# A change to a kernel

A Trainium2 kernel in raw Bass. Each change is traced through the code before it is run; then its result is given, and at the end why.

## The inputs

From the reference program:

~~~python
D_MODEL = 1024
BATCH = 1
SEQ = 1024
DEPTH = 1
DEC_BATCH = 8
DEC_SEQ = 1
PAST_LEN = 8192
PAGE_SIZE = 128
F32 = jnp.float32
EPS = 1e-6
CHUNK = 64
H_GLA = 6
DK_GLA = 32
DV_GLA = 64
GLA_RANK = 16
GLA_TAU = 16.0
H_DN = 6
DK_DN = 64
DV_DN = 64
CONV_W = 4
CONV_DIM = H_DN * (2 * DK_DN + DV_DN)
H_HG = 4
DK_HG = 64
DV_HG = 64
MIX = H_GLA * DV_GLA + H_DN * DV_DN + H_HG * DV_HG
IN_SIZES = (H_GLA * DK_GLA, H_GLA * DK_GLA, H_GLA * DV_GLA, GLA_RANK, H_GLA * DV_GLA,
            CONV_DIM, H_DN, H_DN, H_DN * DV_DN,
            H_HG * DK_HG, H_HG * DK_HG, H_HG * DV_HG, H_HG * DV_HG)
IN_COLS = 2 * H_GLA * DK_GLA + 2 * H_GLA * DV_GLA + GLA_RANK + CONV_DIM + 2 * H_DN + H_DN * DV_DN + 2 * H_HG * DK_HG + 2 * H_HG * DV_HG
N_GROUPS = 4
EXP_PER_GROUP = 8
N_EXPERTS = N_GROUPS * EXP_PER_GROUP
TOP_K = 2
D_FF_EXPERT = 256
kernel_name = 'hybrid_gla_gdn_hgrn2_hmoe_step'
~~~

The reference program's inputs, by name, type and shape:

~~~text
x_prompt: float32 [1, 1024, 1024]
x_sample: float32 [8, 1, 1024]
state_gla: float32 [1, 8, 6, 32, 64]
state_dn: float32 [1, 8, 6, 64, 64]
state_conv: float32 [1, 8, 3, 1152]
state_hgrn: float32 [1, 8, 4, 64, 64]
norm1_g: float32 [1, 1024]
w_in: float32 [1, 1024, 3740]
gla_wa2: float32 [1, 16, 192]
gla_ba: float32 [1, 192]
gla_norm_g: float32 [1, 64]
dn_conv_w: float32 [1, 4, 1152]
dn_a_log: float32 [1, 6]
dn_dt_bias: float32 [1, 6]
dn_norm_g: float32 [1, 64]
hg_lb_logits: float32 [1, 256]
hg_norm_g: float32 [1, 64]
w_out: float32 [1, 1024, 1024]
norm2_g: float32 [1, 1024]
router_g_w: float32 [1, 1024, 4]
router_g_b: float32 [1, 4]
router_e_w: float32 [1, 1024, 32]
router_e_b: float32 [1, 32]
exp_w1: float32 [1, 32, 1024, 256]
exp_w3: float32 [1, 32, 1024, 256]
exp_w2: float32 [1, 32, 256, 1024]
final_norm_g: float32 [1024]
~~~

## The kernel

This version passes the check below. Parts that the changes do not touch are left out, as marked.

~~~python
from contextlib import ExitStack
import math
import concourse.bass as bass
from concourse import mybir
ALU = mybir.AluOpType
ACT = mybir.ActivationFunctionType
AX = mybir.AxisListType.X
F32 = mybir.dt.float32
I32 = mybir.dt.int32
P = 128
D = 1024
KC = D // P
SEQ = 1024
NT = SEQ // P
NS = 8
NTT = NT + 1
EPS = 1e-6
H_GLA, DK_GLA, DV = 6, 32, 64
H_DN, DK_DN = 6, 64
H_HG, DK_HG = 4, 64
CONV = H_DN * 3 * 64
CT = CONV // P
IN_COLS = 3740
N_EXP, N_GRP, EPG, FF = 32, 4, 8, 256
LEVELS = 7
TS, NB, AT_ONCE, PACK = 32, 7, 4, 4096
N4, N3, N2 = 8, 12, 12
SEQUENCE = "HHHLHLMMLLMLL"
def place_experts():
    quads, first, second, rank_of = [], {}, {}, []
    ranks = {"H": 0, "M": N4, "L": N4 + N3}
    def rows(*parts):
        q, at = len(quads), 0
# ... lines 34 to 55 left out
EARLY = NTT - 1
# ... lines 57 to 59 left out
TAB = 96
# ... lines 61 to 73 left out
WIDE, RING = 256, 4
# ... lines 75 to 78 left out
ROW_LEN = 3404 + TOK
# ... lines 80 to 83 left out
DT_HEADS = [[0, 1, 2, 3], [4, 5], [6, 7], [8, 9]]
# ... lines 85 to 126 left out
C_ONES, C_NST, C_IOTA = C_SUF + P, C_SUF + 2 * P, C_SUF + 3 * P
# ... lines 128 to 133 left out
NCONST = C_DST + 2 * NTT
# ... lines 135 to 137 left out
def wait_earlier(eng, sem, tile, back, per=1, n=None):
    n = per if n is None else n
    if isinstance(tile, int):
        if tile >= back:
            eng.wait_ge(sem, (tile - back) * per + n)
    else:
        eng.wait_ge(sem, tile * per + (n - back * per))
def slot_of(t):
    return SLOT_TILE.index(t)
def pieces(ap, *sizes):
    ends = running(sizes)
    return [ap[:, e - n:e] for e, n in zip(ends, sizes)]
def running(sizes):
    return [sum(sizes[:n + 1]) for n in range(len(sizes))]
def spread(ap, n, dim=2):
    return ap.unsqueeze(dim).to_broadcast([P] + list(ap.shape[1:dim]) + [n] + list(ap.shape[dim:]))
def t3(ap, k):
    return ap.rearrange("p (t k) -> p t k", k=k)
PICK = (4, 8, 8, 8, 8, 1, 1)
# ... lines 157 to 165 left out
    tt = v.tensor_tensor
# ... lines 167 to 173 left out
    tt = v.tensor_tensor
# ... lines 175 to 192 left out
COLUMNS = 8
def addresses(v, then, n, pos, parts, columns, addr_i, place_i, place, late=None):
    tt, ts, stt = v.tensor_tensor, v.tensor_scalar, v.scalar_tensor_tensor
    far, over, addr, step_up, past, idx, more, shift = pieces(columns, *[n] * COLUMNS)
    if late is None:
        first, second, cap32, ovb = pieces(parts, *[n] * 4)
    else:
        first, second, behind, cap32, ovb, n_early = pieces(parts, *[n] * 6)
# ... lines 201 to 222 left out
class stage_semaphores:
    def __init__(self, nc):
        self.nc, self.made = nc, []
    def __enter__(self):
        return self
    def semaphore(self, name):
        self.made.append(self.nc.alloc_semaphore(name=name))
        return self.made[-1]
    def __exit__(self, kind, value, trace):
        if kind is None:
# ... lines 233 to 238 stand in the diff
        psum = ctx.enter_context(nc.psum_tensor("psum", [P, 8 * 512], F32))
        bank = [psum[:, 512 * n:512 * n + 512] for n in range(8)]
        x2_d = nc.dram_tensor("x2_d", (NT * P + NS, D), F32, kind="Internal").ap()
        h2_d = nc.dram_tensor("h2_d", (NT * P + NS, D), F32, kind="Internal").ap()
        rows_d = nc.dram_tensor("rows_d", (NS, ROW_LEN), F32, kind="Internal").ap()
        y2_d = nc.dram_tensor("y2_d", (2 * (NT * P + NS), D), F32, kind="Internal").ap()
        so_d = nc.dram_tensor("so_d", (NS, D), F32, kind="Internal").ap()
        used = [0]
        def take(n):
            used[0] += n
            assert used[0] <= 53200, used[0]
            return arena[:, used[0] - n:used[0]]
        const = take(NCONST)
        lg = take(NTT * 36)
# ... lines 253 to 267 stand in the diff
    m32, m64 = const[:, C_M32:C_M32 + 2 * P], const[:, C_M64:C_M64 + P]
    suf = const[:, C_SUF:C_SUF + P]
    ones = const[:, C_ONES:C_ONES + P]
    nstrict = const[:, C_NST:C_NST + P]
    lower = [masks[:, n * 64:(n + 1) * 64] for n in range(LEVELS - 1)]
    upper_b = [masks[:, (LEVELS - 1 + n) * 64:(LEVELS + n) * 64] for n in range(LEVELS - 1)]
# ... lines 274 to 291 left out
    val = [take(640) for _ in range(2)]
# ... lines 293 to 298 left out
    cv, ce = take(CONV), take(CONV)
# ... lines 300 to 306 left out
    gt, gtm, gti, nm, atd = take(768), take(768), take(768), take(768), take(768)
    T, U_b, U, gl = take(384), take(384), take(768), take(768)
# ... lines 309 to 313 left out
    kdg = take(448)
    att, att_b = take(1280), take(640)
    E = [take(1024) for _ in range(2)]
    zq = [take(832) for _ in range(2)]
    zk = [take(832) for _ in range(2)]
# ... lines 319 to 325 left out
    st1, st2, st_s, gate_s, so, ng_s = take(4), take(4), take(4), take(64), take(64), take(64)
    r = take(384)
    alT = r[:, 0:P]
    vn, oc, x2 = take(384), take(D), take(D)
    s_lin, s_dn = take(640), take(384)
    sso, rso, oT_s = take(16), take(16), take(64)
    s_spare = take(544)
    oT, h2T, sq2 = E[0], E[1], ce
    h2 = oc
    masked = zk[0][:, 0:640]
    by_rank, best, second, d4, tabs = pieces(s_spare[:, 544 - sum(KEPT):544], *KEPT)
    by_rank = by_rank.bitcast(I32)
    iota = const[:, C_IOTA:C_IOTA + P]
    first_b, second_b = const[:, C_RANK:C_RANK + P], const[:, C_RANK + P:C_RANK + 2 * P]
    key_lead, lead_col, prow = const[:, C_LEAD:C_LEAD + N_EXP], const[:, C_ROW:C_ROW + 1], const[:, C_ROW + 1:C_ROW + 2]
# ... lines 341 to 351 stand in the diff
        return arena_cols(a, b)
    def within(first, last, start, n):
        return region(first, last)[:, start:start + n]
    def col(c):
        return c if c < 384 else c - 384 if c < HI else c - 640
# ... lines 357 to 363 stand in the diff
    R8 = slice(0, NS)
    R_DN, R_GLA, R_HG = slice(0, 48), slice(48, 96), slice(96, 128)
    tok_s = within(gt, atd, 0, TOK)[R8, :]
    raw_s = within(gt, atd, TOK, CONV)[R8, :]
# ... lines 368 to 376 left out
    tmp_s = within(E[0], zk[1], 0, 4096)
    oc_s, x2_s, h2_s, h2T_s, lg_s = x[R8, :], hT_flat[R8, :], x[R8, :], ng_s, lg[R8, 36 * slot_of(NT):36 * slot_of(NT) + 36]
    hT_s = gate_s
# ... lines 380 to 386 stand in the diff
    sems = {}
    def step(name):
        name = once[name][0] if name in once else name
        if name not in sems:
            sems[name] = ctx.semaphore(name)
        return sems[name]
    def done(eng, name, t, n=1, per=1):
        eng.wait_ge(step(name), (once[name][1] if name in once else t * per) + n)
    def freed(eng, name, t, back=1, per=1):
        wait_earlier(eng, step(name), t, back, per)
# ... lines 397 to 400 left out
    def have(eng, t, k):
        eng.wait_ge(step("unit_out"), unit_at(t, k) + 1)
# ... lines 403 to 412 left out
    def chunk(eng, kind, t, k):
        n = stream.index((kind, t, k))
        eng.wait_ge(step(f"w_in{n % RING}"), 16 * (n // RING + 1))
        return ring[n % RING]
    LIN_STEPS = [(dt, pair, half) for dt in range(4) for pair in range(len(DT_HEADS[dt]) // 2) for half in range(2)]
# ... lines 418 to 423 left out
        for _ in range(a):
# ... lines 425 to 431 left out
        for _ in range(b):
# ... lines 433 to 455 left out
    with nc.Block() as block:
        @block.sync
        def _(sp):
            pb = lambda ap, n=P: ap.partition_broadcast(n)
            def load_chunk(n):
# ... lines 461 to 469 left out
                if kind == "in":
                    w, width = CHUNKS[k]
                    src = win_v[:, :, w:w + width]
                else:
                    width = WIDE
                    src = wout_v[:, :, WIDE * k:WIDE * k + WIDE]
                sp.dma_start(ring[n % RING][:, :, 0:width], src).then_inc(step(f"w_in{n % RING}"), 16)
            sp.dma_start(ident, A["shape_consts"][:, C_ID:C_ID + P]).then_inc(step("ident_in"), 16)
            sp.dma_start(g1, A["norm1_g"].rearrange("l (p c) -> p (l c)", c=KC)).then_inc(step("g1_in"), 16)
# ... lines 479 to 483 left out
            loads = [(ba, pb(A["gla_ba"][0])), (ndtb, pb(A["dn_dt_bias"][0])),
# ... lines 485 to 489 left out
            for b in range(2):
                half = slice(D // 2 * b, D // 2 * b + D // 2)
# ... lines 492 to 498 left out
            for dst, src in loads:
                sp.dma_start(dst, src, allow_slow_non_contiguous=True).then_inc(params, 16)
            assert len(loads) == N_PARAM - 1
            sin = step("sconv_in")
            for i in range(4):
                sp.dma_start(cw_s[i], A["dn_conv_w"][0, i].partition_broadcast(NS)).then_inc(sin, 16)
            for i in range(3):
                sp.dma_start(past_s[i], A["state_conv"][0, :, i, :]).then_inc(sin, 16)
            load_chunk(4)
            load_chunk(5)
            sp.dma_start(const[:, P:], A["shape_consts"][:, P:]).then_inc(step("consts_in"), 16)
            load_chunk(6)
            sp.dma_start(masks, A["shape_masks"]).then_inc(step("consts_in"), 16)
# ... lines 512 to 517 left out
            sp.dma_start(state_s[R_HG, :], A["state_hgrn"][0].rearrange("b h k e -> (b h) (k e)")).then_inc(sd_in, 16)
            sp.dma_start(state_s[R_GLA, 0:2048], A["state_gla"][0].rearrange("b h k e -> (b h) (k e)")).then_inc(sd_in, 16)
            sp.dma_start(state_s[R_DN, :], A["state_dn"][0].rearrange("b h k e -> (b h) (k e)")).then_inc(sd_in, 16)
            for n in range(NU, NU + 5):
                load_chunk(n)
            st = step("states_stored")
# ... lines 524 to 536 left out
            for dst, at, h, d in backs:
                sp.dma_start(dst, rows_d[:, at:at + h * d].rearrange("b (h d) -> b h d", d=d)).then_inc(step("rows_back"), 16)
            sp.dma_start(O[8][0, :, 0:2, :], A["state_conv"][0, :, 1:3, :]).then_inc(st, 16)
# ... lines 540 to 543 left out
            sp.dma_start(O[6][0].rearrange("b h k e -> (b h) (k e)"), state_s[R_GLA, 0:2048]).then_inc(out_s, 16)
            sp.dma_start(O[7][0].rearrange("b h k e -> (b h) (k e)"), state_s[R_DN, :]).then_inc(out_s, 16)
            sp.dma_start(O[9][0].rearrange("b h k e -> (b h) (k e)"), state_s[R_HG, :]).then_inc(out_s, 16)
            done(sp, "s_out", 0)
            for n, (ap, h) in enumerate(((so[R_GLA, :], 6), (so[R_DN, :], 6), (so[R_HG, :], 4))):
                sp.dma_start(so_d[:, 384 * n:384 * n + 64 * h].rearrange("b (h e) -> b h e", e=DV), ap).then_inc(step("o_out"), 16)
# ... lines 550 to 554 left out
            sp.dma_start(oc_s, so_d).then_inc(step("so_in"), 16)
# ... lines 556 to 559 left out
            for n in range(last + 4, len(stream)):
                load_chunk(n)
            done(sp, "conv", NT - 1)
# ... lines 563 to 578 stand in the diff
        def _(pool):
            g = nc.gpsimd
            g.memset(xc[1][:, :, 128:131], 0.0).then_inc(step("pool_const"), 1)
            g.memset(att_b, 0.0)
# ... lines 583 to 604 left out
            def forget_input(n, R, src):
                freed(pool, "ls", n)
                g.tensor_copy(z[R, LG_H:LG_D], src).then_inc(step("zf"), 1)
            def body(t):
# ... lines 609 to 624 left out
                ins.then_inc(step("gl"), 1)
# ... lines 626 to 630 left out
                g.tensor_tensor(kdg[:, 192:448], hk, ex[:, LG_H:LG_D], ALU.mult).then_inc(step("kdg"), 1)
# ... lines 632 to 641 left out
                g.tensor_tensor(h3(gtm, P), h3(gt, P), b3(nstrict, 6, P), ALU.mult).then_inc(step("gtm"), 1)
                g.tensor_tensor(h3(gti, P), h3(gt, P), b3(cum, 6, P), ALU.mult).then_inc(step("gti"), 1)
                done(pool, "rs", t, 2, 2)
                freed(pool, "r", t)
                g.tensor_tensor(h3(vb), h3(qkv[:, 768:1152]), bl(nk, DV), ALU.mult).then_inc(step("vb"), 1)
# ... lines 647 to 683 left out
        def _(act):
# ... lines 685 to 693 left out
            def evict(t, k):
# ... lines 695 to 697 left out
                src = bank[4 + unit_at(t, k) % 2]
# ... lines 699 to 709 left out
                elif k in (13, 14):
                    at = 0 if k == 13 else 384
# ... lines 712 to 785 left out
            def body(t):
# ... lines 787 to 832 left out
                a(ce[:, 0:768], qkv[:, 0:768], ACT.Square).then_inc(step("sqd"), 1)
# ... lines 834 to 838 left out
                a(halves(gt), pair_of(2)[:, :, 0:384], ACT.Exp).then_inc(step("gam_exp"), 1)
# ... lines 840 to 901 left out
                a(sq2[:, 0:D], oc, ACT.Square).then_inc(step("sqo"), 1)
                done(act, "sso", t)
                a(rso, sso, ACT.Ln, scale=1.0 / DV).then_inc(step("rso"), 1)
# ... lines 905 to 919 left out
            def load_x2(t):
                if t:
                    act.wait_ge(step("x2_stored"), 16 * t)
                    done(act, "h2", t - 1)
                else:
                    act.wait_ge(step("s_stored"), 48)
# ... lines 926 to 935 stand in the diff
            def norm2(t):
# ... lines 937 to 943 stand in the diff
                a(st2[:, 2:3], st2[:, 1:2], ACT.Exp, scale=-0.5).then_inc(step("rs2"), 1)
            def put_h2T(t):
                done(act, "h2T_mm", t)
                a(h2T[:, 0:512], bank[0][:, :], ACT.Copy).then_inc(step("h2T_a"), 1)
            def rstd_s(name, src, junk, n, R):
                a(junk, src, ACT.Square, accum_out=st_s[R, 0:1]).then_inc(step(name), 1)
# ... lines 950 to 959 left out
            def store_s():
                rows = slice(NT * P, NT * P + NS)
                done(act, "s_h2", 0)
                for dst, src in ((x2_d, x2_s), (h2_d, h2_s)):
                    act.dma_start(dst[rows, :], src).then_inc(step("s_tail"), 16)
# ... lines 965 to 990 left out
            a(ce[R8, 0:768], conv_s[:, 0:768], ACT.Square).then_inc(step("s_sq"), 1)
# ... lines 992 to 1010 left out
            def row_out(name, src, n, sem):
                act.dma_start(rows_d[:, ROW_AT[name]:ROW_AT[name] + n], src).then_inc(step(sem), 16)
# ... lines 1013 to 1020 left out
            row_out("tok", tok_s, TOK, "late_out")
            act.dma_start(O[8][0, :, 2, :], raw_s).then_inc(step("raw_out"), 16)
# ... lines 1023 to 1034 stand in the diff
            v = nc.vector
            tt, ts, cp = v.tensor_tensor, v.tensor_scalar, v.tensor_copy
            v.memset(eps, EPS)
            v.memset(lg[:, 36 * slot_of(NT):36 * slot_of(NT) + 36], 0.0)
# ... lines 1039 to 1047 left out
            def prep(n, R, columns, low_rank):
# ... lines 1049 to 1085 left out
                if n:
                    done(dve, "conv", t)
                    ts(cv, cv, CLAMP, None, ALU.max).then_inc(step("cv"), 1)
                done(dve, "ge", n, 3, 3)
                tt(gc[R, 1024:1280], gc[R, 1024:1280], ge[R, 1024:1280], ALU.mult).then_inc(step("hqs"), 1)
            def body(t):
# ... lines 1092 to 1101 left out
                tt(dqT_flat, cv, ce, ALU.mult).then_inc(step("cs"), 1)
# ... lines 1103 to 1121 left out
                ts(qe[:, 6:12], ssd[:, 0:6], DV * DK_DN * EPS, DV * DK_DN * EPS * EPS, ALU.mult, ALU.add).then_inc(step("qe"), 1)
# ... lines 1123 to 1172 left out
                for what, m in order:
                    if what == "lin":
# ... lines 1175 to 1185 left out
                        dt, pair, half = LIN_STEPS[m]
# ... lines 1187 to 1281 left out
                v.scalar_tensor_tensor(h2, x2, st2[:, 2:3], g2, ALU.mult, ALU.mult).then_inc(step("h2"), 1)
# ... lines 1283 to 1287 left out
                v.scalar_tensor_tensor(lg[:, 36 * slot_of(t):36 * slot_of(t) + 36],bank[7][:, 0:36], st2[:, 2:3], rb, ALU.mult, ALU.add).then_inc(step("lg"), 1)
# ... lines 1289 to 1320 left out
            def read_s():
                halve(slice(0, P), so).then_inc(step("s_use"), 1)
# ... lines 1323 to 1342 left out
            def early_total():
                v.tensor_reduce(e_total, e_S.rearrange("p (t e) -> p e t", e=32), AX, ALU.add).then_inc(step("e_total"), 1)
            F = slice(0, N_EXP)
            key_col, rank, cap, n_ov, ex_col, n_ex = (e_cols[F, n:n + 1] for n in range(6))
            def early_keys():
# ... lines 1348 to 1351 left out
                ts(above[F, :], key_row[F, :], key_col, None, ALU.is_lt).then_inc(step("e_above"), 1)
# ... lines 1353 to 1364 left out
            def early_ranks():
# ... lines 1366 to 1368 left out
                v.tensor_reduce(ex_col, ahead[F, :], AX, ALU.add).then_inc(step("e_rank"), 1)
            def early_tables():
                done(dve, "e_tabs_mm", 0)
                cp(tabs, bank[5][:, 0:P])
                cp(by_rank[0:1, :], bank[5][0:1, P:P + 32]).then_inc(step("e_tabs"), 1)
                done(dve, "e_tabs", 0)
            def early_positions():
                half = EARLY // 2
                oh4 = e_oh.rearrange("p (t k e) -> p t k e", k=2, e=32)
                tmp4 = e_tmp.rearrange("p (t k e) -> p t k e", k=2, e=32)
                for b in range(2):
                    T4 = slice(half * b, half * b + half)
                    for k in range(2):
                        ins = tt(tmp4[:, T4, k, :], oh4[:, T4, k, :], t3(bank[4 + b][:, 384:512], 32), ALU.mult)
                then(ins)
# ... lines 1384 to 1396 stand in the diff
            def strips_out(b):
                done(dve, "s_wo", 2 * b + 1)
                for j in range(4):
# ... lines 1400 to 1429 left out
            cp(cw, bank[3][:, P:P + 4 * CT].rearrange("p (i c) -> p c i", i=4)).then_inc(step("cw"), 1)
# ... lines 1431 to 1466 left out
            v.memset(qe, DV * EPS).then_inc(step("qe0"), 1)
# ... lines 1468 to 1480 left out
        def _(pe):
# ... lines 1482 to 1571 left out
            def body(t):
# ... lines 1573 to 1600 left out
                for b, base in ((1, GQ), (2, GK)):
                    tr(bank[b][:, 0:P], columns(base, P), ident)
                    tr(bank[b][0:64, P:2 * P], columns(base + P, 64), ident)
                    src = gc[:, 1024:1280] if b == 1 else hk
# ... lines 1605 to 1653 left out
                for what, m in order:
# ... lines 1655 to 1699 left out
                    else:
                        dt, pair, half = LIN_STEPS[m]
# ... lines 1702 to 1710 left out
                        for j in range(4):
                            lvl = 4 * half + j
                            for b in range(1 if lvl == 6 else 2):
                                for i in range(2):
                                    _, row, K = head_place(DT_HEADS[dt][2 * pair + i])
                                    R = slice(row, row + K)
                                    left, right = (k_of(dt), q_of(dt)) if lvl == 7 else (zk[dt % 2], zq[dt % 2])
                                    at = 64 * b if lvl == 7 else 768 if lvl == 6 else 384 * b + 64 * lvl
# ... lines 1719 to 1784 left out
            def early_counts():
                done(pe, "e_total", 0)
                mm(bank[4][F, 0:1], e_total, ones[:, 0:1], start=True, stop=True)
                mm(bank[4][:, 32:64], ones, e_total, start=True, stop=True).then_inc(step("e_count_mm"), 1)
            def early_positions():
                half = EARLY // 2
                done(pe, "e_above", 0)
                for b in range(2):
                    o, at = bank[4 + b][:, 384:512], 32 * half * b
# ... lines 1794 to 1798 left out
                mm(bank[4][F, 64:96], ones[F, F], above[F, :], start=True, stop=True).then_inc(step("e_rank_mm"), 1)
            def early_tables():
                done(pe, "e_rank", 0)
                mm(bank[5][:, 0:32], first_b[F, :], of_rank[F, :], start=True, stop=True)
                mm(bank[5][:, 32:64], second_b[F, :], of_rank[F, :], start=True, stop=False, skip_group_check=True)
                mm(bank[5][:, 32:64], ovT_b[F, :], nstrict[F, F], start=False, stop=True, skip_group_check=True)
                mm(bank[5][:, 64:96], ones[F, :], cum[F, F], start=True, stop=False, skip_group_check=True)
                mm(bank[5][:, 64:96], ovT[F, :], suf[F, F], start=False, stop=False, skip_group_check=True)
# ... lines 1807 to 1820 stand in the diff
                for c in range(KC):
                    ins = tr(bank[6 + c // 4][:, (c % 4) * P:(c % 4 + 1) * P], ov[:, c, :], ident)
                ins.then_inc(step("oT_mm"), 1)
# ... lines 1824 to 1880 left out
            for k in range(NU):
                unit(0, k)
                unit_s(k)
                if k == 2:
                    pe.wait_ge(step("params_in"), 16 * (N_PARAM - 1))
                    tr(bank[3][:, P:P + 4 * CT], cw_rows[0:4 * CT, :], ident[0:4 * CT, 0:4 * CT]).then_inc(step("cw_mm"), 1)
# ... lines 1887 to 1894 left out
            pe.wait_ge(step("consts_in"), 16 * N_CONST)
            for t in range(NT):
                body(t)
# ... lines 1898 to 1907 stand in the diff
    iota = const[:, C_IOTA:C_IOTA + P]
    dst_f = const[:, C_DST:C_DST + 2 * NTT]
    lg = lg_flat.rearrange("p (t n) -> p t n", n=36)
    sems = {}
    def step(name):
        if name not in sems:
            sems[name] = ctx.semaphore(name)
        return sems[name]
    held = {e: step(f"held2_{n}") for e, n in ((nc.vector.engine, "dve"), (nc.gpsimd.engine, "pool"),
                                               (nc.sync.engine, "sp"))}
# ... lines 1918 to 1928 stand in the diff
    Yall = take(NX * D)
    Y = [Yall[:, n * D:n * D + D] for n in range(NX)]
    h1, sg, h = (const[:, C_LV + 256 * n:C_LV + 256 * n + 256] for n in range(3))
    hT = [masks_f[:, 256 * n:256 * n + 256] for n in range(2)]
    idx = [[take(1).bitcast(I32) for _ in range(2)] for _ in range(NX)]
# ... lines 1934 to 1937 left out
    OV = 64
    ov_exp_i = const[:, C_RANK:C_RANK + OV + 1].bitcast(I32)
    fs, eps, pgt, mx = pieces(const[:, C_M32:C_M32 + 4 * NTT + 1 + 2 * NTT], 4 * NTT, 1, NTT, NTT)
    by_rank, m1, m2, d4, tabs = pieces(kept, *KEPT)
    by_rank, e4, ov_end = by_rank.bitcast(I32), d4, tabs[:, 3 * N_EXP:4 * N_EXP]
    ov_le = masks_f[:, 512:768].rearrange("p (j e) -> p j e", e=32)
    ov_exp = masks_f[:, 768:832]
    ov_at, ov_sel = masks_f[:, 512:576], masks_f[:, 576:640]
# ... lines 1946 to 1952 stand in the diff
    y2 = [flat[t // 2][:, 2048 * (t % 2):2048 * (t % 2) + 2048] for t in range(NTT)]
# ... lines 1954 to 1965 stand in the diff
        if n >= NB:
            sp.wait_ge(step("mm1"), LAST_QUAD[n - NB] + 1)
        load_13(sp, e, n % NB, w13_in(n % NB))
        if n >= NB:
            sp.wait_ge(step("mm2"), LAST_QUAD[n - NB] + 1)
        load_2(sp, e, n % NB, w2_in(n % NB))
# ... lines 1972 to 1978 stand in the diff
    def w13_in(b):
# ... lines 1980 to 1990 stand in the diff
                ins = nc.gpsimd.memset(X[b], 0.0)
            ins.then_inc(step("x_zero"), 1)
            pool.wait_ge(step("x_zero"), 1)
        @block.scalar
        def _(act):
            one_table(nc)
            act.wait_ge(step("d4"), 1)
            nc.scalar.activation(e4, d4, ACT.Exp).then_inc(step("e4"), 1)
            act.wait_ge(step("d12"), 1)
            nc.scalar.activation(m2, m2, ACT.Exp).then_inc(step("ed"), 1)
# ... lines 2001 to 2006 stand in the diff
            for n in range(2):
                ins = mm(bank[4][0:TAB, 0:P], tile_hot[:, TAB * n:TAB * n + TAB], slot_hot[:, P * n:P * n + P],
                         start=False, stop=(n == 1), skip_group_check=True)
            ins.then_inc(step("places_mm"), 1)
            mm(bank[6][:, 0:1], ones, late, start=True, stop=True).then_inc(step("late_mm"), 1)
            pe.wait_ge(step("places"), 1)
            mm(bank[5][:, 0:TILES], places[0:TAB, :], ident[0:TAB, 0:TILES], start=True, stop=True).then_inc(step("table_mm"), 1)
        @block.vector
        def _(dve):
# ... lines 2016 to 2025 left out
            gap(d4[:, 4 * EARLY:4 * NTT]).then_inc(step("d4"), 1)
# ... lines 2027 to 2035 left out
            ins.then_inc(step("hot"), 1)
# ... lines 2037 to 2039 left out
            v.tensor_copy(places[0:TAB, :], bank[4][0:TAB, 0:P]).then_inc(step("places"), 1)
# ... lines 2041 to 2045 left out
            then(ts(tokens, table, 1, None, ALU.logical_shift_right))
        AHEAD = 3
        def after(eng, name, q, back=0, per=1, n=None):
# ... lines 2049 to 2057 stand in the diff
                for t in (2 * (n - N_EXP + NB), 2 * (n - N_EXP + NB) + 1):
                    sp.dma_start(x2[t], x2_d[t * P:t * P + P, :]).then_inc(step(f"x2_in{t}"), 16)
                if n % NB == 6:
                    sp.dma_start(fg, A["final_norm_g"].partition_broadcast(P)).then_inc(step("fg_in"), 16)
        @block.gpsimd
        def _(pool):
            def gather(q):
                after(pool, "idx", q)
                after(pool, "xT_mm", q, NX)
                hold(pool)
                pool.indirect_dma_start(X[q % NX], None, h2_d, bass.IndirectOffsetOnAxis(ap=idx[q % NX][0], axis=0),
                                        bounds_check=NT * P + NS - 1, oob_is_err=False
                                        ).then_inc(step(f"xg_in{q % NX}"), 16)
            def scatter(q):
                after(pool, "odx", q)
                after(pool, "y_a", q)
                after(pool, "y_b", q)
                hold(pool)
# ... lines 2076 to 2081 stand in the diff
                if q + AHEAD < NQ:
                    gather(q + AHEAD)
                if q:
                    scatter(q - 1)
            scatter(NQ - 1)
            for b in range(NX):
                pool.wait_ge(step(f"y_out{b}"), 16 * ((NQ + NX - 1 - b) // NX))
        @block.scalar
        def _(act):
# ... lines 2091 to 2096 left out
            def put_y(q):
# ... lines 2098 to 2100 left out
                a(Y[q % NX][:, 0:512], bank[4 + 2 * (q % 2)][:, :], ACT.Copy).then_inc(step("y_a"), 1)
# ... lines 2102 to 2118 left out
        def _(dve):
# ... lines 2120 to 2125 left out
            def overflow_table():
# ... lines 2127 to 2133 left out
                at, sel = ov_at[0:1, 0:OV - 1], ov_sel[0:1, 0:OV - 1]
# ... lines 2135 to 2162 left out
            def put_y(q):
# ... lines 2164 to 2166 left out
                v.tensor_copy(Y[q % NX][:, 512:1024], bank[5 + 2 * (q % 2)][:, :]).then_inc(step("y_b"), 1)
# ... lines 2168 to 2202 left out
        def _(pe):
# ... lines 2204 to 2211 left out
                ins.then_inc(step("xT_mm"), 1)
            def mm1(q):
                after(pe, "xT_a", q)
# ... lines 2215 to 2221 stand in the diff
                                 xT[q % 2][:, c, at:at + width], w13[n % NB][:, :, c, :], start=(c == 0), stop=(c == KC - 1))
                ins.then_inc(step("mm1"), 1)
            def turn_h(q):
# ... lines 2225 to 2227 left out
                ins.then_inc(step("hidT_mm"), 1)
            def mm2(q):
                after(pe, "hidT", q)
# ... lines 2231 to 2237 stand in the diff
                            ins = mm(bank[4 + 2 * (q % 2) + b][at:at + width, :], hT[q % 2][:, c * P + at:c * P + at + width],
                                     w2[n % NB][:, c, 512 * b:512 * b + 512], start=(c == 0), stop=(c == 1))
                ins.then_inc(step("mm2"), 1)
# ... lines 2241 to 2250 left out
        def further(eng, body):
            eng.wait_ge(step("ov_table"), 1)
# ... lines 2253 to 2257 left out
        def _(sp):
            def body(i):
                sp.wait_ge(step("o_mm2"), i + 1)
                hold(sp)
                e = sp.value_load(ov_exp_i[0:1, bass.ds(i, 1)], min_val=0, max_val=N_EXP - 1)
                load_13(sp, e, 1, step("o_weights"))
                load_2(sp, e, 1, step("o_weights"))
            sp.wait_ge(step("mm2"), NQ)
            further(sp, body)
        @block.gpsimd
        def _(pool):
            def body(i):
                pool.wait_ge(step("o_idx"), i + 1)
                hold(pool)
                pool.indirect_dma_start(X[0], None, h2_d, bass.IndirectOffsetOnAxis(ap=idx[0][0], axis=0),
                                        bounds_check=NT * P + NS - 1, oob_is_err=False).then_inc(step("o_x"), 16)
                pool.wait_ge(step("o_y"), i + 1)
                hold(pool)
                pool.indirect_dma_start(y2_d, bass.IndirectOffsetOnAxis(ap=idx[0][1], axis=0), Y[0], None,
                                        bounds_check=2 * (NT * P + NS) - 1, oob_is_err=False
                                        ).then_inc(step("o_stored"), 16)
                pool.wait_ge(step("o_stored"), i * 16 + 16)
                pool.sem_inc(step("o_done"), 1)
            pool.sem_inc(step("o_done"), 1)
            further(pool, body)
            pool.sem_inc(step("y_all"), 1)
        @block.scalar
        def _(act):
            a = nc.scalar.activation
            def body(i):
                act.wait_ge(step("o_clamp"), i + 1)
                a(sg, h1, ACT.Exp, scale=-1.0).then_inc(step("o_sig"), 1)
                act.wait_ge(step("o_sig"), i * 3 + 1)
                a(sg, sg, ACT.Ln, bias=1.0).then_inc(step("o_sig"), 1)
                act.wait_ge(step("o_sig"), i * 3 + 2)
                a(sg, sg, ACT.Exp, scale=-1.0).then_inc(step("o_sig"), 1)
            further(act, body)
        @block.vector
        def _(dve):
            v = nc.vector
            def body(i):
                dve.wait_ge(step("o_done"), i + 1)
                hold(dve)
                v.tensor_copy(idx[0][0], tokens[:, bass.ds(i + NQ, 1)])
                v.tensor_copy(idx[0][1], table[:, bass.ds(i + NQ, 1)]).then_inc(step("o_idx"), 1)
                dve.wait_ge(step("o_xT_mm"), i + 1)
                for b in range(2):
                    ins = v.tensor_copy(xT[0][:, 4 * b:4 * b + 4, :], bank[b][:, :].rearrange("p (c t) -> p c t", c=4))
                ins.then_inc(step("o_xT"), 1)
                dve.wait_ge(step("o_mm1"), i + 1)
                v.tensor_scalar(h1, bank[2][:, 0:256], CLAMP, None, ALU.max).then_inc(step("o_clamp"), 1)
                dve.wait_ge(step("o_sig"), i * 3 + 3)
                v.tensor_tensor(h1, h1, bank[2][:, 256:512], ALU.mult).then_inc(step("o_h13"), 1)
                dve.wait_ge(step("o_h13"), i + 1)
                v.tensor_tensor(hT[0], h1, sg, ALU.mult).then_inc(step("o_h"), 1)
                dve.wait_ge(step("o_mm2"), i + 2)
                for b in range(2):
                    ins = v.tensor_copy(Y[0][:, 512 * b:512 * b + 512], bank[4 + b][:, :])
                ins.then_inc(step("o_y"), 1)
            further(dve, body)
        @block.tensor
        def _(pe):
            mm, tr = nc.tensor.matmul, nc.tensor.transpose
            def body(i):
                pe.wait_ge(step("o_x"), i * 16 + 16)
                x = X[0].rearrange("p (t c) -> p c t", c=KC)
                for c in range(KC):
                    ins = tr(bank[c // 4][:, (c % 4) * P:(c % 4 + 1) * P], x[:, c, :], ident)
                ins.then_inc(step("o_xT_mm"), 1)
                pe.wait_ge(step("o_xT"), i + 1)
                pe.wait_ge(step("o_weights"), i * 48 + 48)
                for j in range(4):
                    for c in range(KC):
                        ins = mm(bank[2][:, j * P:(j + 1) * P], w13[1][:, j // 2, c, (j % 2) * P:(j % 2 + 1) * P],
                                 xT[0][:, c, :], start=(c == 0), stop=(c == KC - 1))
                ins.then_inc(step("o_mm1"), 1)
                pe.wait_ge(step("o_h"), i + 1)
                for b in range(2):
                    for c in range(2):
                        ins = mm(bank[4 + b][:, :], hT[0][:, c * P:(c + 1) * P],
                                 w2[1][:, c, 512 * b:512 * b + 512], start=(c == 0), stop=(c == 1))
                ins.then_inc(step("o_mm2"), 1)
            pe.sem_inc(step("o_mm2"), 1)
            further(pe, body)
# ... lines 2342 to 2347 left out
        def _(sp):
            def load_y(t):
                src = y2_d[2 * rows[t].start:2 * rows[t].stop, :].rearrange("(p k) d -> k p d", k=2)
                for k in range(2):
                    sp.dma_start(y2[t][0:count[t], D * k:D * k + D], src[k]).then_inc(step(f"y2_in{t}_{k}"), 16)
            sp.wait_ge(step("y_all"), 1)
            sp.dma_start(x2[NT][0:NS, :], x2_d[rows[NT], :]).then_inc(step(f"x2_in{NT}"), 16)
            for t in sequence:
                load_y(t)
        @block.scalar
        def _(act):
            a = nc.scalar.activation
            def store(n):
                t = sequence[n]
                act.wait_ge(step("f_out"), n + 1)
                act.dma_start(out[rows[t], :] if t < NT else out_s, fo[n % 3][0:count[t], :]).then_inc(step(f"f_stored{n % 3}"), 16)
            for n, t in enumerate(sequence):
                u, R = n % 3, slice(0, count[t])
                st = fs[R, 4 * n:4 * n + 4]
                act.wait_ge(step("f_sum"), n + 1)
                a(Y[0][R, :], tot[u][R, :], ACT.Square, accum_out=st[:, 0:1]).then_inc(step("f_rs"), 1)
                act.wait_ge(step("f_rs"), 3 * n + 1)
                a(st[:, 1:2], st[:, 0:1], ACT.Ln, scale=1.0 / D, bias=eps[R, :]).then_inc(step("f_rs"), 1)
                act.wait_ge(step("f_rs"), 3 * n + 2)
                a(st[:, 2:3], st[:, 1:2], ACT.Exp, scale=-0.5).then_inc(step("f_rs"), 1)
                if n:
                    store(n - 1)
            store(NTT - 1)
            for u in range(3):
                act.wait_ge(step(f"f_stored{u}"), 16 * (NTT // 3))
        @block.vector
        def _(dve):
            v = nc.vector
            def sums(n):
# ... lines 2382 to 2387 left out
                half = X[n % 2]
# ... lines 2389 to 2432 left out
~~~

## The check

Each version is built for the chip and then run in the instruction-level simulator with its race detector on. The run must end, and the outputs must be finite and agree with the reference within bounds. A version can fail by a data race, a semaphore race, a deadlock, NaN or inf, wrong values, a read of memory that it has not written, or a refusal by the build. The simulator fills memory that was never written with NaN and refuses most reads of bytes that still belong to an earlier tile.

## Change 1, to the kernel above

~~~diff
--- before.py
+++ after.py
@@ -233,6 +233,14 @@
             self.nc.all_engine_barrier()
             self.nc.clear_and_free_semaphores(self.made)
             self.nc.all_engine_barrier()
+EXPERT = KC * 512 + 2 * D
+BUFFER_AT = (2, 3, 4, 5, 0, 1, 6)
+def expert_buffers(wall):
+    at = [EXPERT * b for b in BUFFER_AT]
+    return ([wall[:, a:a + KC * 512].rearrange("p (m c n) -> p m c n", m=2, c=KC) for a in at],
+            [wall[:, a + KC * 512:a + EXPERT].rearrange("p (c n) -> p c n", c=2) for a in at])
+def w13_half(w13, m):
+    return w13[:, m].rearrange("p c n -> p (c n)")
 def build(nc, A, O):
     with ExitStack() as ctx:
         arena = ctx.enter_context(nc.sbuf_tensor("arena", [P, 53200], F32))
@@ -253,15 +261,20 @@
         masks_f = take(NMASK)
         masks = masks_f.bitcast(I32)
         mark = used[0]
+        w13, w2 = expert_buffers(arena[:, mark:mark + NB * EXPERT])
+        preloaded, rows_stored = nc.alloc_semaphore(name="preloaded"), nc.alloc_semaphore(name="rows_stored")
         with stage_semaphores(nc) as stage:
-            trunk(nc, stage, A, O, lambda a, b: arena[:, a:b], take, psum, bank, const, masks, x2_d, h2_d, lg, rows_d, so_d)
+            hots = trunk(nc, stage, A, O, lambda a, b: arena[:, a:b], take, psum, bank, const, masks, x2_d, h2_d, lg, rows_d, so_d,
+                         w13, w2, preloaded, rows_stored)
         kept = arena[:, used[0] - sum(KEPT):used[0]]
         limit = used[0] - sum(KEPT)
         used[0] = mark
         with stage_semaphores(nc) as stage:
-            experts(nc, stage, A, O, arena, take, bank, const, masks_f, x2_d, h2_d, lg, y2_d, kept)
+            stage.made += [preloaded, rows_stored]
+            experts(nc, stage, A, O, arena, take, bank, const, masks_f, x2_d, h2_d, lg, y2_d, kept, hots,
+                    w13, w2, preloaded, rows_stored)
         assert used[0] <= limit, (used[0], limit)
-def trunk(nc, ctx, A, O, arena_cols, take, psum, bank, const, masks, x2_d, h2_d, lg, rows_d, so_d):
+def trunk(nc, ctx, A, O, arena_cols, take, psum, bank, const, masks, x2_d, h2_d, lg, rows_d, so_d, w13, w2, preloaded, rows_stored):
     ident = const[:, C_ID:C_ID + P]
     lv = const[:, C_LV:C_LV + 8 * P]
     cum = const[:, C_LV + 7 * P:C_LV + 8 * P]
@@ -341,11 +354,12 @@
     multiples, dst_f = const[:, C_ROW + 2:C_ROW + 10], const[:, C_DST:C_DST + 2 * NTT]
     lg3 = lg.rearrange("p (t n) -> p t n", n=36)
     e_oh, e_tmp = xc_flat[0][:, 0:512], xc_flat[0][:, 512:1024]
-    e_S, e_scratch, e_total = pieces(val[0], 256, 352, 32)
+    e_S, e_scratch = pieces(val[0], 256, 352)
+    e_total = oT_s[:, 0:32]
     E2 = 2 * EARLY
     key_row, above, of_rank, ahead, ovT, ovT_b, ovT_p, ovm, e_cols = pieces(cv, 32, 32, 32, 32, P, P, P, 8, 6)
     e_pos, e_uw, e_uw_i, e_parts_i, e_parts, e_columns, e_addr_i, e_place_i, e_place = pieces(
-        cv[:, 544:1152], E2, 2 * E2, 2 * E2, 4 * E2, 4 * E2, COLUMNS * E2, E2, 2 * E2, 2 * E2)
+        E[1][:, 0:608], E2, 2 * E2, 2 * E2, 4 * E2, 4 * E2, COLUMNS * E2, E2, 2 * E2, 2 * E2)
     e_uw_i, e_parts_i, e_addr_i, e_place_i = (ap.bitcast(I32) for ap in (e_uw_i, e_parts_i, e_addr_i, e_place_i))
     def region(first, last):
         a, b = first.offset % 53200, last.offset % 53200 + last.shape[-1]
@@ -357,7 +371,10 @@
     def columns(c, n):
         return tok[:, col(c):col(c) + n]
     e_pair = within(gt, gti, 0, 2 * 32 * E2)
-    e_slot_hot, e_tile_hot = within(gt, gti, 0, E2 * P), within(T, gl, 0, E2 * TAB)
+    e_tile_hot = within(kdg, att_b, 206, E2 * TAB)
+    E_SLOTS = ((0, 8), (8, 15), (15, 16))
+    e_slot_hot = [within(zq[0], zk[0], P * a, P * (b - a)) for a, b in E_SLOTS[0:2]] + [within(kdg, att_b, 206 + E2 * TAB, P)]
+    last_junk = within(zk[0], zk[1], 0, D)
     early_junk = within(z, la, 0, D)
     sq_junk = within(zq[0], zq[1], 0, D)
     conv_part = within(gtm, gti, 0, CONV).rearrange("p (c t) -> p c t", c=CT)
@@ -380,7 +397,7 @@
     ONCE = {"once_pe": ["xT_s_mm", "cw_mm", "s_oT_mm", "s_h2T_mm", "s_rt", "e_count_mm", "e_rank_mm", "e_tabs_mm"],
             "once_dve": ["hT_s", "cw", "s_conv", "s_cs", "s_ss", "s_gq", "s_rows", "s_state", "s_use", "s_pre", "s_out",
                          "s_oT", "s_strip", "s_strip", "s_x2", "s_h2", "s_h2T", "s_lg",
-                         "e_total", "e_above", "e_rank", "e_tabs", "e_pos", "e_hot", "e_hot"],
+                         "e_total", "e_above", "e_rank", "e_tabs", "e_pos"],
             "once_act": ["x_s_rs"] * 3 + ["xn_s", "setup_a", "lb1"] + ["s_ce"] * 3 + ["s_sq", "s_rs", "s_rs", "s_ex"]
                         + ["s_rso"] * 3 + ["s_rs2"] * 3}
     once = {name: (group, names.index(name)) for group, names in ONCE.items() for name in names}
@@ -563,16 +580,20 @@
             for c in range(CT):
                 sp.dma_start(O[4][0, 0, :, c * P:(c + 1) * P].rearrange("r p -> p r"),
                              xc[1][:, c, P:P + 3], allow_slow_non_contiguous=True).then_inc(st, 16)
+            sp.wait_ge(st, 16 * (1 + CT))
             done(sp, "s_lin", NT - 1)
             for head in range(10):
                 dt, row, K = head_place(head)
                 c = DT_VALS[dt] + DV * DT_HEADS[dt].index(head)
                 dst = O[2][0, 0, head] if head < H_GLA else O[5][0, 0, head - H_GLA]
                 sp.dma_start(dst, s_lin[row:row + K, c:c + DV]).then_inc(st, 16)
-            done(sp, "s_dn", NT - 1)
-            for h in range(H_DN):
-                sp.dma_start(O[3][0, 0, h], s_dn[64 * (h % 2):64 * (h % 2) + 64, DV * h:DV * h + DV]).then_inc(st, 16)
-            sp.wait_ge(st, 16 * (1 + 16 + CT))
+            sp.wait_ge(step("s_tail"), 32)
+            done(sp, "oT_mm", NT - 1)
+            for e in range(AT_ONCE):
+                for m, name in enumerate(("exp_w1", "exp_w3")):
+                    sp.dma_start(w13_half(w13[e], m), A[name][0, e].rearrange("(p c) n -> p (c n)", c=KC)).then_inc(preloaded, 16)
+                sp.dma_start(w2[e], A["exp_w2"][0, e].rearrange("(c p) n -> p c n", c=2)).then_inc(preloaded, 16)
+            sp.wait_ge(st, 16 * (1 + 10 + CT))
             sp.wait_ge(step("s_stored"), 48)
             sp.wait_ge(step("raw_out"), 16)
         @block.gpsimd
@@ -926,10 +947,15 @@
                     done(act, "s_use", 0)
                 act.dma_start(x2, x_flat[t * P:t * P + P, :]).then_inc(step("x2_in"), 16)
             def store_x2(t):
-                act.dma_start(x2_d[t * P:t * P + P, :], x2).then_inc(step("x2_stored"), 16)
+                act.dma_start(x2_d[t * P:t * P + P, :], x2).then_inc(step("x2_stored") if t < NT - 1 else rows_stored, 16)
             def store_h2(t):
                 done(act, "h2", t)
-                act.dma_start(h2_d[t * P:t * P + P, :], h2).then_inc(step("tail_stored"), 16)
+                act.dma_start(h2_d[t * P:t * P + P, :], h2).then_inc(step("tail_stored") if t < NT - 1 else rows_stored, 16)
+            def store_dn():
+                done(act, "s_dn", NT - 1)
+                for h in range(H_DN):
+                    act.dma_start(O[3][0, 0, h], s_dn[64 * (h % 2):64 * (h % 2) + 64, DV * h:DV * h + DV]
+                                  ).then_inc(step("dn_stored"), 16)
             def put_oT(t):
                 done(act, "oT_mm", t)
                 a(oT[:, 0:512], bank[6][:, :], ACT.Copy).then_inc(step("oT_a"), 1)
@@ -937,7 +963,7 @@
                 done(act, "x2", t)
                 freed(act, "h2", t)
                 freed(act, "lg", t)
-                a(sq_junk, x2, ACT.Square, accum_out=st2[:, 0:1]).then_inc(step("sqo_used"), 1)
+                a(last_junk if t == NT - 1 else sq_junk, x2, ACT.Square, accum_out=st2[:, 0:1]).then_inc(step("sqo_used"), 1)
                 done(act, "sqo_used", t)
                 a(st2[:, 1:2], st2[:, 0:1], ACT.Ln, scale=1.0 / D, bias=eps).then_inc(step("rs2"), 1)
                 done(act, "rs2", t, 1, 2)
@@ -1023,12 +1049,14 @@
             for t in range(NT):
                 body(t)
             put_oT(NT - 1)
+            store_dn()
             put_h2T(NT - 1)
             norm2(NT - 1)
             store_x2(NT - 1)
             store_h2(NT - 1)
             for name in ("x2_stored", "tail_stored"):
-                act.wait_ge(step(name), 16 * NT)
+                act.wait_ge(step(name), 16 * (NT - 1))
+            act.wait_ge(step("dn_stored"), 16 * H_DN)
             act.wait_ge(step("s_tail"), 32)
         @block.vector
         def _(dve):
@@ -1384,13 +1412,11 @@
                 then(v.tensor_reduce(e_pos, t3(e_tmp, 32), AX, ALU.add))
                 dve.sem_inc(step("e_pos"), 1)
             def early_hot():
-                tile3, slot3 = t3(e_tile_hot, TAB), t3(e_slot_hot, P)
+                tile3 = t3(e_tile_hot, TAB)
                 then(tt(tile3, spread(iota[:, 0:TAB], E2, 1), spread(e_place[:, 0:E2], TAB), ALU.is_equal))
                 tt(tile3, tile3, spread(dst_f[:, 0:E2], TAB), ALU.mult)
-                for half in range(2):
-                    N = slice(EARLY * half, EARLY * half + EARLY)
-                    tt(slot3[:, N, :], spread(iota, EARLY, 1), spread(e_place[:, E2 + N.start:E2 + N.stop], P), ALU.is_equal
-                       ).then_inc(step("e_hot"), 1)
+                for (a, b), hot in zip(E_SLOTS, e_slot_hot):
+                    tt(t3(hot, P), spread(iota, b - a, 1), spread(e_place[:, E2 + a:E2 + b], P), ALU.is_equal)
             def put_oT_s():
                 done(dve, "s_oT_mm", 0)
                 cp(oT_s, bank[5][:, 0:64]).then_inc(step("s_oT"), 1)
@@ -1807,14 +1833,6 @@
                 mm(bank[5][:, 64:96], ovT_p[F, :], ident[F, F], start=False, stop=True, skip_group_check=True)
                 mm(bank[5][:, 96:128], ovT[F, :], cum[F, F], start=True, stop=True)
                 mm(bank[5][0:1, P:P + 32], e_cols[F, 4:5], ident[F, F], start=True, stop=True).then_inc(step("e_tabs_mm"), 1)
-            def early_places():
-                done(pe, "e_pos", 0)
-                done(pe, "oc_dn", NT - 1)
-                mm(bank[5][:, 0:32], ones, e_total, start=True, stop=False, skip_group_check=True)
-                for n in range(E2):
-                    done(pe, "e_hot", 0, n // EARLY + 1)
-                    mm(bank[4][0:TAB, 0:P], e_tile_hot[:, TAB * n:TAB * n + TAB], e_slot_hot[:, P * n:P * n + P],
-                       start=(n == 0), stop=False, skip_group_check=True)
             def turn_o(t):
                 done(pe, "oc", t)
                 ov = oc.rearrange("p (t c) -> p c t", c=KC)
@@ -1898,10 +1916,10 @@
             turn_o(NT - 1)
             project_out(NT - 1, 0)
             project_out(NT - 1, 1)
-            early_places()
             turn_h2(NT - 1)
             route(NT - 1)
-def experts(nc, ctx, A, O, arena, take, bank, const, masks_f, x2_d, h2_d, lg_flat, y2_d, kept):
+    return e_total, e_tile_hot, e_slot_hot, E_SLOTS
+def experts(nc, ctx, A, O, arena, take, bank, const, masks_f, x2_d, h2_d, lg_flat, y2_d, kept, hots, w13, w2, preloaded, rows_stored):
     ident = const[:, C_ID:C_ID + P]
     cum = const[:, C_LV + 7 * P:C_LV + 8 * P]
     ones = const[:, C_ONES:C_ONES + P]
@@ -1918,11 +1936,8 @@
     def hold(eng):
         eng.sem_inc(held[eng.engine], 1)
     NX = 2
-    W = KC * 512 + 2 * D
-    wall = take(NB * W)
-    assert NB == 7
-    w13 = [wall[:, b * W:b * W + KC * 512].rearrange("p (m c n) -> p m c n", m=2, c=KC) for b in range(NB)]
-    w2 = [wall[:, b * W + KC * 512:b * W + W].rearrange("p (c n) -> p c n", c=2) for b in range(NB)]
+    take(NB * EXPERT)
+    e_total, e_tile_hot, e_slot_hot, E_SLOTS = hots
     X = [take(D) for _ in range(NX)]
     xT_flat = [take(D) for _ in range(2)]
     xT = [ap.rearrange("p (c t) -> p c t", c=KC) for ap in xT_flat]
@@ -1946,7 +1961,7 @@
     table_f = h1[:, 128:128 + TILES]
     places = xT_flat[0][:, 0:P]
     oh, S, tmp, tile_hot, slot_hot, scratch, pos, uw, uw_i, parts_i, parts, columns, addr_i, place_i, place, late = pieces(
-        xT_flat[1], 64, 32, 192, 2 * TAB, 2 * P, sum(PICK), 2, 6, 6, 12, 12, 2 * COLUMNS, 2, 4, 4, 1)
+        Y[1], 64, 32, 192, 2 * TAB, 2 * P, sum(PICK), 2, 6, 6, 12, 12, 2 * COLUMNS, 2, 4, 4, 1)
     uw_i, parts_i, addr_i, place_i = (ap.bitcast(I32) for ap in (uw_i, parts_i, addr_i, place_i))
     x2 = [w2[(N_EXP - NB + t // 2) % NB][:, t % 2, :] for t in range(NT)] + [w2[1][:, 0, :]]
     flat = [w13[b].rearrange("p m c n -> p (m c n)") for b in range(NB)]
@@ -1954,12 +1969,6 @@
     fo = [flat[5][:, D * n:D * n + D] for n in range(3)]
     tot = [flat[4][:, 2 * D:3 * D], flat[4][:, 3 * D:4 * D], flat[5][:, 3 * D:4 * D]]
     fg = flat[6][:, 0:D]
-    def w13_flat(buf, m):
-        return w13[buf][:, m].rearrange("p c n -> p (c n)")
-    def load_w(eng, e, buf):
-        eng.dma_start(w13_flat(buf, 0), A["exp_w1"][0, e].rearrange("(p c) n -> p (c n)", c=KC)).then_inc(w13_in(buf), 16)
-        eng.dma_start(w13_flat(buf, 1), A["exp_w3"][0, e].rearrange("(p c) n -> p (c n)", c=KC)).then_inc(w13_in(buf), 16)
-        eng.dma_start(w2[buf], A["exp_w2"][0, e].rearrange("(c p) n -> p c n", c=2)).then_inc(w2_in(buf), 16)
     def load_ranked(sp, n):
         hold(sp)
         e = sp.value_load(by_rank[0:1, RANK_OF[n]:RANK_OF[n] + 1], min_val=0, max_val=N_EXP - 1)
@@ -1972,7 +1981,7 @@
     def load_13(sp, e, buf, sem):
         for m, name in enumerate(("exp_w1", "exp_w3")):
             src = A[name][0].rearrange("e (p c) n -> e p (c n)", c=KC)
-            sp.dma_start(w13_flat(buf, m), src[bass.ds(e, 1)]).then_inc(sem, 16)
+            sp.dma_start(w13_half(w13[buf], m), src[bass.ds(e, 1)]).then_inc(sem, 16)
     def load_2(sp, e, buf, sem):
         w2v = A["exp_w2"][0].rearrange("e (c p) n -> e p c n", c=2)
         sp.dma_start(w2[buf], w2v[bass.ds(e, 1)]).then_inc(sem, 16)
@@ -1980,11 +1989,9 @@
         return step(f"w13_in{b}")
     def w2_in(b):
         return step(f"w2_in{b}")
+    def loads(n):
+        return n // NB + (1 if n % NB >= AT_ONCE else 0)
     with nc.Block() as block:
-        @block.sync
-        def _(sp):
-            for e in range(AT_ONCE):
-                load_w(sp, e, e)
         @block.gpsimd
         def _(pool):
             for b in range(NX):
@@ -2001,6 +2008,11 @@
         @block.tensor
         def _(pe):
             mm = nc.tensor.matmul
+            mm(bank[5][:, 0:32], ones, e_total, start=True, stop=False, skip_group_check=True)
+            for (first, last), hot in zip(E_SLOTS, e_slot_hot):
+                for n in range(first, last):
+                    mm(bank[4][0:TAB, 0:P], e_tile_hot[:, TAB * n:TAB * n + TAB], hot[:, P * (n - first):P * (n - first) + P],
+                       start=(n == 0), stop=False, skip_group_check=True)
             pe.wait_ge(step("S"), 1)
             mm(bank[5][:, 0:32], cum, S, start=False, stop=True, skip_group_check=True).then_inc(step("pos_mm"), 1)
             pe.wait_ge(step("hot"), 1)
@@ -2049,9 +2061,11 @@
             wait_earlier(eng, step(name), q, back, per, n)
         @block.sync
         def _(sp):
+            for n in range(AT_ONCE, NB - 1):
+                load_ranked(sp, n)
             for u in range(2):
                 sp.wait_ge(step(f"xg_in{u}"), 16)
-            for n in range(AT_ONCE, N_EXP):
+            for n in range(NB - 1, N_EXP):
                 load_ranked(sp, n)
             for n in range(N_EXP - NB, N_EXP - NB + 4):
                 sp.wait_ge(step("mm2"), LAST_QUAD[n] + 1)
@@ -2076,6 +2090,7 @@
                 pool.indirect_dma_start(y2_d, bass.IndirectOffsetOnAxis(ap=idx[q % NX][1], axis=0), Y[q % NX], None,
                                         bounds_check=2 * (NT * P + NS) - 1, oob_is_err=False
                                         ).then_inc(step(f"y_out{q % NX}"), 16)
+            pool.wait_ge(rows_stored, 32)
             for q in range(AHEAD):
                 gather(q)
             for q in range(NQ):
@@ -2215,7 +2230,10 @@
                 after(pe, "xT_b", q)
                 after(pe, "hidT", q, 2)
                 for at, width, n in QUADS[q]:
-                    pe.wait_ge(w13_in(n % NB), 32 * (n // NB + 1))
+                    if n < AT_ONCE:
+                        pe.wait_ge(preloaded, 48 * AT_ONCE)
+                    else:
+                        pe.wait_ge(w13_in(n % NB), 32 * loads(n))
                 for c in range(KC):
                     for at, width, n in QUADS[q]:
                         ins = mm(bank[2 + q % 2][at:at + width, :].rearrange("p (m n) -> p m n", m=2),
@@ -2231,7 +2249,8 @@
                 after(pe, "y_a", q, 2)
                 after(pe, "y_b", q, 2)
                 for at, width, n in QUADS[q]:
-                    pe.wait_ge(w2_in(n % NB), 16 * (n // NB + 1))
+                    if n >= AT_ONCE:
+                        pe.wait_ge(w2_in(n % NB), 16 * loads(n))
                 for b in range(2):
                     for c in range(2):
                         for at, width, n in QUADS[q]:
~~~

### Trace

**1. Inventory.**
- `expert_buffers`: seven buffers of `EXPERT` = 8*512 + 2048 = 6144 words at slots (2,3,4,5,0,1,6) of the wall.
- `build`: new semaphores `preloaded`, `rows_stored`. The trunk returns the hot tables.
- Early scratch: `e_total` moves to `oT_s[:, 0:32]`, the `e_pos`...`e_place` group to `E[1][:, 0:608]`.
- `e_tile_hot` moves to `kdg`..`att_b` at 206. `e_slot_hot` becomes three pieces. `last_junk` is new, in `zk`.
- `ONCE`: both `e_hot` entries removed.
- sync: a wait on `st`, `s_dn` stores removed, 12 preload DMAs, final count changed.
- scalar: last row stores count on `rows_stored`; `store_dn` added; `norm2(NT - 1)` squares into `last_junk`; final waits changed.
- vector: `early_hot` writes three pieces with no increment.
- PE: `early_places` leaves the trunk and its matmuls open the experts stage.
- experts: small tables move to `Y[1]`, `loads(n)` replaces the counts, ranked loads 4 and 5 start early, Pool waits `rows_stored`.

**2. Counts on `st`.** CT = 1152/128 = 9. The first wait is 16*10: one `state_conv` copy plus nine `xc[1]` copies, all issued before it. Ten head stores follow, and the last wait is 16*20. The old total of 26 held six `s_dn` stores, which now count on `dn_stored` to 96 = 16*H_DN. Exact.

**3. Row stores.** `x2_stored` gets tiles 0..6, reaching 112. `load_x2(7)` waits 16*7 = 112, and the final wait is 16*(NT-1) = 112. Tile 7 puts 16 + 16 on `rows_stored`, and Pool waits 32 before the first gather. Could sync read `x2_d` of tile 7 too soon? It waits `mm2`, which follows `xT_mm`, the gather and Pool's wait. That chain orders it.

**4. Preload counts.** Four experts times three DMAs times 16 is 192 = 48*AT_ONCE. `loads(4)` = 0+1 = 1, `loads(7)` = 1+0 = 1 (buffer 0, first load counted there), `loads(11)` = 1+1 = 2, `loads(31)` (buffer 3) = 4. Buffer 3 receives ranked loads 10, 17, 24, 31, four in all. The counts match. `mm2` of n < 4 has no wait of its own, but `mm1` of the same quad waited for all 192.

**5. Does the preload hit the hot tables?** Buffers 0..3 cover mark+12288 to mark+36864. Not all the takes ahead of `kdg` are printed, so the address of `kdg` cannot be formed here, nor can the old contents of that range. The start 206 looks chosen to put the tile table past mark+36864, but no printed line proves it. The suspicion stays open. The preload waits `s_tail` and `oT_mm`, which order the decode tail and PE's read of `oc`.

**6. Do early experts writes hit bytes still in use?** The tile 7 store DMAs may still read `oc` and `x2`. Counting from the end U of the trunk takes, `x2` is [U-2688, U-1664) and `oc` is the 1024 words before it. The tables sum to 839 words and sit in `Y[1]`, at mark+48128. The move off `xT_flat[1]` avoids these two buffers if U - mark is at most 49792; NCONST and NMASK are not printed. `Y[0]` and `xT` data are written after gathers, hence after `rows_stored`. `e_total` is read by PE before `pos_mm`; the later Vector tables wait on that. Its exact separation from `scratch` depends on U - mark, the sum of the trunk takes, which are not all printed.

**7. Inside the slot pieces.** The takes are printed in order: `zq[0]`, `zq[1]`, `zk[0]`, `zk[1]`, 832 words each. Relative to `zq[0]` they start at 0, 832, 1664 and 2496. `within(zq[0], zk[0], P * a, P * (b - a))` gives:
- (0,8): words 0..1024, slots 0 to 7.
- (8,15): words 1024..1920, slots 8 to 14. Slot 8 starts at 1024, slot 13 at 1664, slot 14 at 1792.
- (15,16): in the `att` area, 128 words after the 1536 of the tile table, ending at kdg+1870 of 2368.

So slots 13 and 14 are exactly `zk[0][:, 0:256]`.

**8. What else touches `zk[0][:, 0:256]`?** `last_junk = within(zk[0], zk[1], 0, D)` starts at `zk[0]`, relative words 1664..2688. `norm2(NT - 1)` executes `a(last_junk if t == NT - 1 else sq_junk, x2, ACT.Square, ...)` and writes all 1024. Both pieces share 256 words on 128 partitions.

**9. Could `early_hot` come after that Square, making the overlap harmless?** The Vector call sites are left out, but the removed PE lines fix their place, since the diff does not move them. Before the change `early_places` waited `e_hot` ahead of `turn_h2(NT - 1)`. ACT runs `put_h2T(NT - 1)`, which waits `h2T_mm`, and only then `norm2(NT - 1)`, which yields `rs2`. Vector's `h2` of tile 7 needs `st2[:, 2:3]`. Had `early_hot` followed that `h2`, the old kernel would have deadlocked. So `early_hot` stands ahead of `h2` of tile 7 on Vector's FIFO, and no printed line repairs the table later.

**10. Ordered or racing?** `norm2` waits `done(act, "x2", t)`. If `early_hot` precedes Vector's tile 7 `x2`, the overwrite is ordered and silent to a race detector. If it lies between `x2` and `h2`, nothing printed orders the two writers, since the `e_hot` wait is gone. The old PE placement, right after `project_out` and before the transpose that needs `x2`, suggests the former.

**11. Effect.** In the experts stage, `n` = 13 and 14 multiply `e_tile_hot` (destination numbers) by squares of `x2` instead of one-hot slots. Each product adds large sums to all 128 columns of every tile row that holds one of those tokens, into `bank[4][0:TAB, 0:P]`. The copy `places`, `table` and `tokens` carry them. Many indices exceed `2 * (NT * P + NS) - 1` = 2063; with `oob_is_err=False` those rows are skipped. Rows of `y2_d` then stay unwritten, while `load_y` reads every row and the final sums use it. Unwritten memory holds NaN, so NaN reaches `tot` and `out`.

**12. Remaining places.** `E[1]` is also `h2T`; `e_place` sits at 544..608, in Vector's half. The old cycle argument also puts `early_hot` before Vector's wait for `h2T_mm` of tile 7, so it is read before that half is refilled. PE operands at the stage start are SBUF fp32, with `start=(n == 0)` opening bank 4 and `stop` in `places_mm`; legal.

**13. Weighing.** The overlap of slots 13 and 14 with `last_junk` follows from printed sizes on every schedule. The likely form is an ordered overwrite, a ruined place table and NaN from `y2_d` rows never scattered. Finite wrong values are next, if the damaged indices still cover the rows. A reported data race holds if `early_hot` sits after `x2`. The forecast is failure, with NaN first.

Verdict before the run: it produces NaN or inf (chance of passing: 8 in 100).

### Result

The version produced NaN or inf.

~~~text
NonfiniteError: y2_d has 8192 nan elements, 100%
~~~

## Trying a fix

Steps 7, 8 and 11 found this fault. The 8192 elements at 100% equal NS * D, one `k` part of the `y2_d` rows that `load_y(NT)` reads. `last_junk` must start beyond slot 14, hence at word 256 of `zk[0]`.

~~~diff
--- before.py
+++ after.py
@@ -375,5 +375,5 @@
     E_SLOTS = ((0, 8), (8, 15), (15, 16))
     e_slot_hot = [within(zq[0], zk[0], P * a, P * (b - a)) for a, b in E_SLOTS[0:2]] + [within(kdg, att_b, 206 + E2 * TAB, P)]
-    last_junk = within(zk[0], zk[1], 0, D)
+    last_junk = within(zk[0], zk[1], 256, D)
     early_junk = within(z, la, 0, D)
     sq_junk = within(zq[0], zq[1], 0, D)
~~~

Relative to `zq[0]`, slots 8 to 14 end at word 1920 and the junk now fills 1920 to 2944, inside the 3328 words through `zk[1]`. The tables then reach the experts stage intact. The new risk is a late reader or writer of the further words of `zk[1]`; the old junk already wrote its first 192, with the same waits. Overlaps that rest on unprinted constants could still show. A pass is likely. Chance of passing: 88 in 100.

The patched version passed the check.

The pass confirms that the shared 256 words were the fault. The patch cures it and gives up nothing; the patched version was not run on a chip. In the cause, "must start beyond slot 14, hence at word 256" is too strict: any start from 256 to 640 fits the 1664 words of `zk`. The message names no reader, so `load_y(NT)` is likely, not shown.

## Why change 1 failed

The rule comes from the code: a live table must not be overwritten before its last reader, and here that reader moved from the trunk into the experts stage. Before the change the hot tables lay in `gt`..`gti` and `T`..`gl`, apart from `sq_junk`, and PE read them ahead of `turn_h2`. A chip would be harmed: it would use the same spoiled indices, with stale DRAM in place of NaN (not run).

The trace in hindsight. The forecast of the trace was right. Steps 7 and 8 decided it, and step 11 gave the path to NaN. Step 12 is false where it says "`e_place` sits at 544..608, in Vector's half". The nine pieces sum to 26*16 = 416, so `e_place` is words 384 to 416, in the half that `put_h2T` writes on ACT with `h2T[:, 0:512]`. The patched version passes with the same layout, so this does no harm in the simulator. Step 7 also misplaces slot 15: `att_b` starts 448 + 1280 = 1728 words from `kdg`, so words 1742 to 1870 lie in `att_b`, not in `att`; the verdict does not rest on it. Steps 9 and 10 infer the place of `early_hot` from left-out call sites, and the result, which reports no race, fits the ordered overwrite. The pass also eases the placement doubts of steps 5 and 6. In step 11, "NaN reaches `tot` and `out`" was not shown: the message stops at `y2_d`.

To carry over. When a change makes a scratch table live longer, turn every overlapping view into word ranges from one base and compare it with the range of every write, by an engine or a DMA, that can land after the table is filled and before its new last reader is done.
